# A change to a kernel

A Trainium2 kernel in raw Bass for eight cores. Each change is traced through the code before it is run; then its result is given, and at the end why.

## The inputs

From the reference program:

~~~python
D_MODEL = 1024
BATCH = 16
SEQ = 256
DEPTH = 1
DEC_BATCH = 2
DEC_SEQ = 1024
PAST_LEN = 256
GRID_W = 64
HEAD_DIM = 64
H_A = 8
H_B = 8
KV_B = 2
G_B = H_B // KV_B
W_A = H_A * HEAD_DIM
W_B = H_B * HEAD_DIM
KV_W_B = KV_B * HEAD_DIM
MIX_WIDTH = W_A + W_B
IN_WIDTH = 3 * W_A + W_B + 2 * KV_W_B
NA_ROWS = 8
NA_COLS = 16
SWA_WINDOW = 128
BLOCK = 128
D_FF = 2816
ROPE_THETA = 10000.0
EPS = 1e-6
NEG_INF = -1e30
def setup_inputs(seed: int = 0) -> dict:
    key = jax.random.key(seed)
    ks = jax.random.split(key, 24)
    nrm = lambda k, shape, s: jax.random.normal(k, shape, jnp.float32) * s
    gain = lambda k, shape: 1.0 + 0.01 * jax.random.normal(k, shape, jnp.float32)
    return {
        'x_prompt': nrm(ks[0], (BATCH, SEQ, D_MODEL), 1.0),
        'x_sample': nrm(ks[1], (DEC_BATCH, DEC_SEQ, D_MODEL), 1.0),
        'cache_a_k': nrm(ks[2], (DEC_BATCH, DEPTH, PAST_LEN, H_A, HEAD_DIM), 1.0),
        'cache_a_v': nrm(ks[3], (DEC_BATCH, DEPTH, PAST_LEN, H_A, HEAD_DIM), 1.0),
        'cache_b_k': nrm(ks[4], (DEC_BATCH, DEPTH, PAST_LEN, KV_B, HEAD_DIM), 1.0),
        'cache_b_v': nrm(ks[5], (DEC_BATCH, DEPTH, PAST_LEN, KV_B, HEAD_DIM), 1.0),
        'c': nrm(ks[6], (DEC_BATCH, D_MODEL), 1.0),
        'c_ctx': nrm(ks[7], (D_MODEL,), 1.0),
        'w_mod': nrm(ks[8], (DEPTH, D_MODEL, 6 * D_MODEL), 0.5 * D_MODEL ** -0.5),
        'b_mod': nrm(ks[9], (DEPTH, 6 * D_MODEL), 0.01),
        'g_mix_pre': gain(ks[10], (DEPTH, D_MODEL)),
        'g_mix_post': gain(ks[11], (DEPTH, D_MODEL)),
        'g_ffn_pre': gain(ks[12], (DEPTH, D_MODEL)),
        'g_ffn_post': gain(ks[13], (DEPTH, D_MODEL)),
        'w_in': nrm(ks[14], (DEPTH, D_MODEL, IN_WIDTH), D_MODEL ** -0.5),
        'rpb_a': nrm(ks[15], (DEPTH, H_A, 2 * NA_ROWS - 1, 2 * NA_COLS - 1), 0.1),
        'sink_b': nrm(ks[16], (DEPTH, KV_B, G_B), 0.5),
        'g_grp_a': gain(ks[17], (DEPTH, W_A)),
        'g_grp_b': gain(ks[18], (DEPTH, W_B)),
        'w_out': nrm(ks[19], (DEPTH, MIX_WIDTH, D_MODEL), MIX_WIDTH ** -0.5),
        'w_up': nrm(ks[20], (DEPTH, D_MODEL, 2 * D_FF), D_MODEL ** -0.5),
        'conv_w': nrm(ks[21], (DEPTH, 3, 2 * D_FF), 3 ** -0.5),
        'conv_b': nrm(ks[22], (DEPTH, 2 * D_FF), 0.01),
        'w_down': nrm(ks[23], (DEPTH, D_FF, D_MODEL), D_FF ** -0.5),
    }
~~~

## The kernel

This version passes the check below. Parts that the changes do not touch are left out, as marked.

~~~python
import numpy as np
import concourse.bass as bass
import concourse.mybir as mybir
from concourse.bass_utils import run_bass_kernel_spmd
F32 = mybir.dt.float32
BF16 = mybir.dt.bfloat16
AF = mybir.ActivationFunctionType
ALU = mybir.AluOpType
EPS = 1e-6
NEG = -30000.0
D = 1024
NW = 768
NO = 258
NKB = 514
DFF = 2816
NPAIR = 22
NWU = 14
NH2 = 772
HBW = 1161
SWW = 774
IN_SPECS = [
    ("xp", [512, D]), ("xw", [NW, D]), ("xh", [2, D]),
# ... lines 23 to 29 left out
OUT_SPECS = [
# ... lines 31 to 34 left out
class Sem:
    def __init__(self, nc, name, plan):
        self.h = nc.alloc_semaphore(name)
        self.name = name
        self.plan = plan
        self.n = 0
    def tick(self, key, n=1):
        self.n += n
        self.plan[(self.name, key)] = self.n
        return n
    def at(self, key):
        return self.plan[(self.name, key)] if self.plan["full"] else self.plan.get((self.name, key), 1)
class Eng:
    def __init__(self, e):
        self.e = e
        self.seen = {}
    def wait_ge(self, sem, key):
        v = sem.at(key)
        if self.seen.get(sem.name, 0) < v:
            self.e.wait_ge(sem.h, v)
            self.seen[sem.name] = v
class Arena:
    def __init__(self, nc, lo, hi):
        self.nc, self.pos, self.hi = nc, lo, hi
    def take(self, name, shape, dtype, align=32):
        size = int(np.prod(shape[1:])) * mybir.dt.size(dtype)
        t = self.nc.alloc_sbuf_tensor_at(name, list(shape), dtype, offset=self.pos)
        self.pos += (size + align - 1) // align * align
        assert self.pos <= self.hi, (name, self.pos, self.hi)
        return t
def h2col(t):
    return 128 * t + t // 2 + (1 if t >= 4 else 0)
PAIRS_O = [4, 5, 6, 7, 0, 1, 2, 3]
UNITS_O = [(i, part) for i in PAIRS_O for part in (("c0", "c1", "b1", "b2") if i >= 4 else ("c0", "c1", "u1", "u2", "u3"))]
NUP = 16
def oa_segs(part):
    return {
        "c0": (258, [("C", 0, 0, 258, 0)]),
        "c1": (258, [("C", 1, 0, 258, 0)]),
        "u1": (452, [("W", 0, 0, 129, 0), ("W", 1, 0, 257, 129), ("W", 5, 193, 258, 386), ("W", 5, 0, 1, 451)]),
        "u2": (451, [("W", 2, 0, 258, 0), ("W", 4, 65, 258, 258)]),
        "u3": (258, [("W", 3, 0, 258, 0)]),
        "b1": (388, [("B", 0, 0, 129, 0), ("B", 1, 0, 257, 129), ("X", 0, 0, 258, 386)]),
        "b2": (386, [("B", 2, 1, 258, 0), ("B", 3, 129, 258, 257)]),
    }[part]
def unit_of(u):
    return (u // 8, u % 8, None) if u < NUP else (2,) + UNITS_O[u - NUP]
def first_of_pair(u):
    return u < NUP or unit_of(u)[2] == "c0"
def last_of_pair(u):
    return u < NUP or unit_of(u)[2] in ("b2", "u3")
def pair_no(u):
    return u if u < NUP else NUP + PAIRS_O.index(unit_of(u)[1])
def group_no(n):
    return n // 4
def attn(lo, hi):
    out, late = [], []
    for u in range(lo, hi + 2):
        st = []
        if u < hi:
            st.append(("qk", u))
        if u - 2 >= lo:
            st.append(("pv", u - 2))
            if last_of_pair(u - 2):
                n = pair_no(u - 2)
                st.append(("fin", n))
                if n % 4 == 3:
                    late.append((len(out) + 1, ("gn", n // 4)))
        st += [x for k, x in late if k == len(out)]
        out.append(st)
    out.append([x for k, x in late if k == len(out)])
    return out
def norm(i):
    return [("nq", i), ("nr", i), ("nx", i)]
def schedule():
    s = norm(0) + [("nq", 1), ("nr", 1), ("nx", 1), ("tp", 0)] + norm(2) + [("tp", 1)] + norm(3) + [("tp", 2), ("tp", 3)]
    s += [("cm", 2), ("cm", 3), ("cm", 0), ("cm", 1), ("mod", 0, 0)]
    s += [("kv", t) for t in range(4)] + [("K", t) for t in range(4)]
    for c in range(4):
        s += [("qa", c), ("KT", c)]
    s += [("V", t) for t in range(4)]
    s += [("qb", 0), ("nq", 4), ("nq", 5), ("qb", 1), ("nr", 4), ("nr", 5), ("nx", 4), ("qb", 2), ("nx", 5), ("nq", 6), ("nq", 7), ("tp", 4), ("qb", 3)]
    rows_in = [[("tp", 5), ("nr", 6), ("nr", 7), ("nx", 6), ("nq", 8), ("nq", 9)], [("tp", 6), ("nx", 7), ("nr", 8), ("mod", 1, 0)],
               [("tp", 7), ("nx", 8), ("nr", 9)], [("tp", 8), ("nx", 9)], [("tp", 9), ("mod", 1, 1)]]
    wp = [("kaW", c, 0) for c in range(4)] + [("kaW", c, 1) for c in range(4)] + [("qbO", c) for c in range(4)]
    wp += [("kbW", 0), ("kbW", 1), ("vbW",), ("vx",)] + [("qaO", c) for c in range(4)] + [("vaW", t) for t in range(6)] + [("gt", 4), ("gt", 5)]
    pa = attn(0, NUP)
    done = 0
    for k, st in enumerate(pa):
        s += st
        if k < len(rows_in):
            s += rows_in[k]
        if k >= 2:
            upto = (k - 1) * len(wp) // (len(pa) - 2)
            s += wp[done:upto]
            done = upto
    more = {}
    for y in range(4):
        k = 6 + 8 * y
        for d, x in ((0, [("wo", y, 0)]), (4, [("wo", y, 1), ("cm", 6 + y)]), (6, [("rs", y)]), (7, [("res", y), ("nq", 10 + y)]), (9, [("nr", 10 + y)]),
                     (10, [("nx", 10 + y)]), (12, [("t2", y)])):
            more.setdefault(k + d, []).extend(x)
    oa = attn(NUP, NUP + len(UNITS_O))
    for k, st in enumerate(oa):
        s += st + more.pop(k, [])
    s += [("gt", 10), ("gt", 11)]
    for k in sorted(more):
        s += more[k]
    s += [("m2P",)]
    s += [("wo", 6, 0), ("wo", 6, 1), ("wo", 4, 0), ("res", 6), ("wo", 4, 1)] + norm(14) + [("wo", 5, 0), ("res", 4), ("wo", 5, 1)] + norm(15)
    s += [("up", 0), ("res", 5), ("t2", 6), ("up", 1)] + norm(16) + [("t2", 4), ("up", 2), ("t2", 5)]
    return s
SCHED = schedule()
UP_PP = [3, 0, 1, 2]
def bank_table():
    banks, before, owner = {}, {}, {}
    tn = pn = sn = an = 0
    for st in SCHED:
# ... lines 153 to 157 left out
        elif k == "KT" or k == "tp" and st[1] < 4:
            b = (2 + tn % 2,)
            tn += 1
        elif k in ("K", "kv", "qa", "V", "qb"):
            b = (4 + pn % 4,)
            pn += 1
        elif k in ("qk", "gn"):
# ... lines 165 to 187 left out
        before[st] = prev
    return banks, before, owner
BANKS, BEFORE, LAST_OWNER = bank_table()
def evict_table():
    ev, n = {}, 0
    for st in SCHED:
# ... lines 194 to 197 left out
        elif k in ("qaO", "kaW", "vbW", "vx", "vaW"):
# ... lines 199 to 203 left out
EV = evict_table()
ROPES = [st for st in SCHED if st[0] in ("qbO", "kbW")]
Y_OF_NORM = {10: 0, 11: 1, 12: 2, 13: 3, 14: 6, 15: 4, 16: 5}
NORM_OF_Y = {y: i for i, y in Y_OF_NORM.items()}
def emit(nc, plan):
    di = {n: nc.dram_tensor(n, list(sh), F32, kind="ExternalInput") for n, sh in IN_SPECS}
    do = {n: nc.dram_tensor(n, list(sh), F32, kind="ExternalOutput") for n, sh in OUT_SPECS}
    gscr = nc.dram_tensor("gscr", [2, 2, 2, 512], F32, kind="Internal")
    pp = [nc.alloc_psum_tensor("pp%d" % i, [128, 1024], F32) for i in range(4)]
    ps = [pp[i // 2].ap()[:, 512 * (i % 2):512 * (i % 2) + 512] for i in range(8)]
    psb = [pp[i // 2].ap().bitcast(BF16)[:, 1024 * (i % 2):1024 * (i % 2) + 1024] for i in range(8)]
    pe, act, dve, pool, sp = Eng(nc.tensor), Eng(nc.scalar), Eng(nc.vector), Eng(nc.gpsimd), Eng(nc.sync)
    def sem(name):
        return Sem(nc, name, plan)
    pe_tp, pe_cm, pe_pj, pe_qk, pe_pv, pe_gn, pe_wo, pe_up, pe_down = (
        sem("pe_" + x) for x in ("tp", "cm", "pj", "qk", "pv", "gn", "wo", "up", "down"))
    act_norm, act_ev, act_attn, act_y, act_ffn = (sem("act_" + x) for x in ("norm", "ev", "attn", "y", "ffn"))
    dve_norm, dve_ev, dve_attn, dve_y, dve_ffn = (sem("dve_" + x) for x in ("norm", "ev", "attn", "y", "ffn"))
    pool_cast, pool_rope, pool_sq, pool_gate, pool_a = (sem("pool_" + x) for x in ("cast", "rope", "sq", "gate", "a"))
    l_id, l_cst, l_rope, l_ckv, l_swm, l_wo, l_wd, l_xh = (sem("l_" + x) for x in ("id", "cst", "rope", "ckv", "swm", "wo", "wd", "xh"))
    l_xp = [sem("l_xp%d" % i) for i in range(4)]
    l_xw = [sem("l_xw%d" % i) for i in range(6)]
# ... lines 226 to 231 left out
    s_k, s_kv, s_v = sem("s_k"), sem("s_kv"), sem("s_v")
# ... lines 233 to 242 left out
    AB = keep.take("AB", [128, 2, 2, 16], F32)
    smN = keep.take("smN", [128, 4, 4], F32)
    smY = keep.take("smY", [128, 4, 4], F32)
    xP = keep.take("xP", [128, 4, D], F32)
    xO = keep.take("xO", [128, 2, D], F32)
    xH = keep.take("xH", [2, D], F32)
# ... lines 249 to 260 left out
    wo = wo_.take("wo", [128, 8, D], BF16)
# ... lines 262 to 266 left out
    QT_O = q.take("QT_O", [128, 8, NO], BF16)
    KT_W = q.take("KT_W", [128, 4, NW], BF16)
    KB_W = q.take("KB_W", [128, NKB], BF16, 64)
    V_W = q.take("V_W", [128, 6, 512], BF16)
    V_B = q.take("V_B", [128, 512], BF16)
    V_X = q.take("V_X", [128, 128], BF16)
    KT_C = q.take("KT_C", [128, 5, 256], BF16)
    V_C = q.take("V_C", [128, 2, 640], BF16)
# ... lines 275 to 277 left out
    PT = [a.take("PT%d" % i, [128, 2, 512], BF16) for i in range(4)]
    k_lo = a.pos
    OT = [a.take("OT%d" % i, [128, 4, NO], F32) for i in range(2)]
    g_ = Arena(nc, k_lo, a.pos)
    graw = g_.take("graw", [2, 2, 512], F32)
    ytmp2 = Arena(nc, k_lo + 4 * NO * 4, a.pos).take("ytmp2", [2, D], F32)
# ... lines 284 to 288 left out
    sq = a.take("sq", [128, 4, NO], BF16, 64)
# ... lines 290 to 293 left out
    ytmp = [a.take("ytmp%d" % i, [128, D], F32) for i in range(2)]
    yjunk = [a.take("yjunk%d" % i, [128, 512], BF16) for i in range(2)]
    xn_lo = a.pos
    xn = [a.take("xn%d" % i, [128, D], BF16) for i in range(2)]
# ... lines 298 to 305 left out
    stg_kv = kv_.take("stg_kv", [128, 4, 256], F32)
# ... lines 307 to 315 left out
    QT_P = p_.take("QT_P", [128, 8, 512], BF16)
    KT_P = p_.take("KT_P", [128, 5, 512], BF16)
    V_P = p_.take("V_P", [128, 4, 640], BF16)
# ... lines 319 to 323 left out
    HB = [hb_.take("HB%d" % i, [128, 2, HBW], BF16) for i in range(2)]
# ... lines 325 to 327 left out
    h2T = h2_.take("h2T", [128, 8, NH2], BF16)
    sw_ = Arena(nc, tail + 9344 + 12352, END)
    SWM = sw_.take("SWM", [128, SWW], BF16)
# ... lines 331 to 343 left out
    gcol = cst[:, 206:238].rearrange("p (w n) -> p w n", w=2)
    bcol = cst[:, 238:302].rearrange("p (w a n) -> p w a n", w=2, a=2)
    def on_act(i):
        return i < 4 or i < 10 and i % 2 == 0 or i > 14
    def norm_rows(i):
        if i < 4:
            return xP[:, i, :], 128
        if i < 10:
            t = i - 4
            return (xO[:, t - 2, :] if t in (2, 3) else xws[t if t < 2 else t - 2][:]), 128
        return y_rows(Y_OF_NORM[i])[0:2]
    def y_rows(y):
        if y < 4:
            return xP[:, y, :], 128, 0
        if y < 6:
            return xO[:, y - 4, :], 128, 1
        return xH[0:2, :], 2, 1
    wup_v = di["w_up"].ap()
    MOD_SLOT = {2: 0, 3: 1, 0: 2, 1: 3}
    def mod_slot(jc):
        return MOD_SLOT[jc] if jc < 4 else jc % 2
    def tensor_program():
        def bank_free(st):
            for p in BEFORE.get(st, []):
# ... lines 368 to 386 left out
                elif EV[p] == "act":
                    pe.wait_ge(act_ev, p)
                else:
                    pe.wait_ge(dve_ev, p)
        def transposes(st, i):
            p = norm_rows(i)[1]
            pe.wait_ge(l_id, "all")
            pe.wait_ge(dve_norm, ("xn", i))
            for kc in range(8):
                b, o = (BANKS[st][0], kc) if len(BANKS[st]) == 1 else (BANKS[st][kc % 2], kc // 2)
                ins = pe.e.transpose(out=psb[b][:, o * 128:o * 128 + p], in_=xn[i % 2][0:p, kc * 128:(kc + 1) * 128], identity=identb[0:p, 0:p])
            ins.then_inc(pe_tp.h, pe_tp.tick(st))
        def contract(pb, lhsT, rhs, first=None):
            for kc in range(8):
                if first is not None:
                    pe.wait_ge(first[kc], (first[8], kc))
                ins = pe.e.matmul(pb, lhsT=lhsT(kc), rhs=rhs(kc), start=(kc == 0), stop=(kc == 7))
            return ins
# ... lines 405 to 444 left out
        def condition(st):
            jc = st[1]
            pe.wait_ge(act_norm, "sT")
            pe.wait_ge(l_wm[mod_slot(jc)], jc)
            for ct in range(4):
                o = (jc % 2) * 8 + ct * 2
                for kc in range(8):
                    ins = pe.e.matmul(ps[BANKS[st][0]][:, o:o + 2], lhsT=wm[mod_slot(jc)][:, kc, ct * 128:(ct + 1) * 128], rhs=sT[:, kc, :],
                                      start=(kc == 0), stop=(kc == 7))
            ins.then_inc(pe_cm.h, pe_cm.tick(st))
        def gate(st):
            jc = st[1]
            pe.wait_ge(l_wm[mod_slot(jc)], jc)
            for kc in range(8):
                ins = pe.e.matmul(ps[BANKS[st][0]][0:2, :], lhsT=sT[:, kc, :], rhs=wm[mod_slot(jc)][:, kc, :], start=(kc == 0), stop=(kc == 7))
            ins.then_inc(pe_cm.h, pe_cm.tick(st))
        def scores(st):
# ... lines 462 to 465 left out
            if s < 2:
                if u == 0:
                    for t in range(4):
                        pe.wait_ge(act_ev if EV[("KT", t)] == "act" else dve_ev, ("KT", t))
                        pe.wait_ge(act_ev if EV[("qb", t)] == "act" else dve_ev, ("qb", t))
                for k2 in range(2):
                    for p in range(2):
                        lo = 64 * p
                        ins = pe.e.matmul(ps[b[p]][:, k2 * 256:(k2 + 1) * 256], lhsT=KT_P[lo:lo + 64, kc, s * 256 + k2 * 128:s * 256 + (k2 + 1) * 128],
                                          rhs=QT_P[lo:lo + 64, i, s * 256:(s + 1) * 256], start=True, stop=True)
                ins.then_inc(pe_qk.h, pe_qk.tick(u))
                return
            width, runs = oa_segs(part)
# ... lines 479 to 556 left out
        def up_part(u, lo, hi):
            g, gv = u // 2, u % 2
            pu = pp[UP_PP[u % 4]]
            for kc in range(8):
                ins = pe.e.matmul(pu[:, lo:hi], lhsT=wu[g % NWU][:, kc, gv, :], rhs=h2T[:, kc, lo:hi], start=(kc == 0), stop=(kc == 7))
            return ins
        for st in SCHED:
# ... lines 564 to 630 left out
    def y_banks(y):
        if y < 7:
            return [ps[BANKS[("wo", y, hf)][0]] for hf in range(2)]
        b = 2 * UP_PP[(y - 7) % 4]
        return [ps[b], ps[b + 1]]
# ... lines 636 to 665 left out
        if k == "vbW":
            return plain(V_B[:], pb[:, :])
        return plain(V_X[0:2, :], pb[0:2, 0:128])
    def h2_cols(y, kc):
        st = ("t2", y)
        src = psb[BANKS[st][kc % 2]][:, kc // 2 * 128:kc // 2 * 128 + (2 if y == 6 else 128)]
        return h2T[:, kc, 514:NH2:257] if y == 6 else h2T[:, kc, h2col(y):h2col(y) + 128], src
    def scalar_program():
        def scaled(o, i):
            return act.e.activation(out=o, in_=i, func=AF.Copy, scale=0.125)
        def plain(o, i):
            return act.e.activation(out=o, in_=i, func=AF.Copy)
        def norm_squares(i):
            rows_, p = norm_rows(i)
            sm = smN[0:p, i % 4, :]
            if i < 4:
                act.wait_ge(l_xp[i], "in")
            elif i < 10:
                act.wait_ge(l_xw[i - 4], "in")
            else:
                act.wait_ge(dve_y, ("x", Y_OF_NORM[i], 1))
            if i >= 4:
                act.wait_ge(dve_norm, ("xn", i - 4))
            act.e.activation(out=(junk_a if i < 10 else junk)[0:p, :], in_=rows_, func=AF.Square, accum_out=sm[:, 0:1]).then_inc(act_norm.h, act_norm.tick(("ssq", i)))
        def norm_root(i):
            p = norm_rows(i)[1]
            sm = smN[0:p, i % 4, :]
            act.wait_ge(dve_norm, "eps")
            act.wait_ge(act_norm if on_act(i) else dve_norm, ("ssq", i))
            if not on_act(i):
                act.wait_ge(dve_norm, ("xn", i - 4))
            act.e.activation(out=sm[:, 1:2], in_=sm[:, 0:1], func=AF.Ln, scale=1.0 / D, bias=epsb[0:p, 0:1]).then_inc(act_norm.h, act_norm.tick(("ln", i)))
            act.wait_ge(act_norm, ("ln", i))
            act.e.activation(out=sm[:, 1:2], in_=sm[:, 1:2], func=AF.Exp, scale=-0.5).then_inc(act_norm.h, act_norm.tick(("rstd", i)))
        def post_squares(y, hf, pe_sem, junk_):
            p = 2 if y == 6 else 128
            act.wait_ge(pe_sem, (y, hf))
            act.wait_ge(dve_y, ("x", PRIOR[y], 1))
            act.e.activation(out=junk_[hf][0:p, :], in_=y_banks(y)[hf][0:p, :], func=AF.Square,
                             accum_out=smY[0:p, y % 4, hf:hf + 1]).then_inc(act_y.h, act_y.tick(("ysq", y, hf)))
        def post_rstd(y):
            sm = smY[0:2 if y == 6 else 128, y % 4, :]
            act.wait_ge(dve_y, ("half", y))
            if y < 4:
                act.wait_ge(dve_y, ("ysq", y, 1))
            else:
                act.wait_ge(act_y, ("ysq", y, 1))
            act.e.activation(out=sm[:, 3:4], in_=sm[:, 1:2], func=AF.Ln, scale=1.0 / D, bias=sm[:, 2:3]).then_inc(act_y.h, act_y.tick(("yln", y)))
            act.wait_ge(act_y, ("yln", y))
            act.e.activation(out=sm[:, 3:4], in_=sm[:, 3:4], func=AF.Exp, scale=-0.5).then_inc(act_y.h, act_y.tick(("yrs", y)))
        act.wait_ge(l_cst, "all")
        act.e.activation(out=sT[:], in_=condT, func=AF.Silu).then_inc(act_norm.h, act_norm.tick("sT"))
        act.e.activation(out=esT[:], in_=sinkT, func=AF.Exp).then_inc(act_norm.h, act_norm.tick("es"))
        for st in SCHED:
            k = st[0]
# ... lines 721 to 737 left out
            elif k == "fin":
# ... lines 739 to 747 left out
                R = Rb[n % 2][:, 0:w]
# ... lines 749 to 768 left out
            elif k == "wo":
                if st[1] >= 4:
                    post_squares(st[1], st[2], pe_wo, yjunk)
                    if st[2] == 1:
                        post_rstd(st[1])
            elif k == "gt" and st[1] >= 10:
                act.wait_ge(pe_cm, st)
                act.e.activation(out=graw[:, st[1] % 2, :], in_=ps[BANKS[st][0]][0:2, :], func=AF.Copy).then_inc(act_norm.h, act_norm.tick(st))
            elif k == "t2" and st[1] >= 4:
                y = st[1]
                act.wait_ge(pe_tp, st)
                act.wait_ge(dve_norm, "AB1")
                for kc in range(1, 8, 2):
# ... lines 782 to 798 left out
    PRIOR = {4: 0, 5: 1, 6: 2, 7: 3, 8: 4, 9: 5, 10: 6, 11: 7, 12: 8}
    assert all(y - PRIOR[y] == 4 for y in PRIOR)
    def vector_program():
        def scaled(o, i):
            return dve.e.tensor_scalar_mul(out=o, in0=i, scalar1=0.125)
        def plain(o, i):
            return dve.e.tensor_copy(out=o, in_=i)
        def norm_squares(i):
            rows_, p = norm_rows(i)
            if i >= 10:
                dve.wait_ge(pool_rope, "end")
                dve.wait_ge(dve_y, ("x", Y_OF_NORM[i], 1))
            else:
                dve.wait_ge(l_xw[i - 4], "in")
            dve.wait_ge(act_norm, ("rstd", i - 4))
            dve.e.scalar_tensor_tensor(out=junk[0:p, :], in0=rows_, scalar=1.0, in1=rows_, op0=ALU.mult, op1=ALU.mult,
                                       accum_out=smN[0:p, i % 4, 0:1]).then_inc(dve_norm.h, dve_norm.tick(("ssq", i)))
        def norm_scale(i):
            rows_, p = norm_rows(i)
            dve.wait_ge(act_norm, ("rstd", i))
            if i >= 2:
                dve.wait_ge(pe_tp, ("tp", i - 2) if i - 2 < 10 else ("t2", Y_OF_NORM[i - 2]))
            dve.e.tensor_scalar_mul(out=xn[i % 2][0:p, :], in0=rows_, scalar1=smN[0:p, i % 4, 1:2]).then_inc(dve_norm.h, dve_norm.tick(("xn", i)))
        def modulate(dst, w, kc, rr):
            return dve.e.tensor_scalar(out=dst, in0=dst, scalar1=AB[:, w, 0, 2 * kc + rr:2 * kc + rr + 1],
                                       scalar2=AB[:, w, 1, 2 * kc + rr:2 * kc + rr + 1], op0=ALU.mult, op1=ALU.add)
        def scales(w):
            dve.wait_ge(dve_norm, ("cm", 6 * w + 3))
            dve.e.scalar_tensor_tensor(out=AB[:, w, 0, :], in0=AB[:, w, 0, :], scalar=1.0, in1=gcol[:, w, :],
                                       op0=ALU.add, op1=ALU.mult).then_inc(dve_norm.h, dve_norm.tick("AB%d" % w))
        def post_gate(y, hf, yt):
            p, rr = (y_rows(y) if y < 7 else y_rows(y - 7))[1:3]
            which, sl = 0 if y < 7 else 1, slice(hf * 512, (hf + 1) * 512)
            sm, bank = smY[0:p, y % 4, :], y_banks(y)[hf][0:p, :]
            half = lambda: dve.e.tensor_scalar(out=sm[:, 2:3], in0=sm[:, 0:1], scalar1=1.0 / D, scalar2=EPS, op0=ALU.mult,
                                               op1=ALU.add).then_inc(dve_y.h, dve_y.tick(("half", y)))
            if y < 4:
                dve.wait_ge(l_gate[0], "all")
                dve.wait_ge(pe_wo, (y, hf))
                dve.e.tensor_copy(out=yt[0:p, sl], in_=bank).then_inc(dve_y.h, dve_y.tick(("yfree", y, hf)))
                dve.wait_ge(dve_y, ("yfree", y, hf))
                dve.e.scalar_tensor_tensor(out=yjunk[hf][0:p, :], in0=yt[0:p, sl], scalar=1.0, in1=yt[0:p, sl], op0=ALU.mult, op1=ALU.mult,
                                           accum_out=sm[:, hf:hf + 1]).then_inc(dve_y.h, dve_y.tick(("ysq", y, hf)))
                dve.wait_ge(dve_y, ("ysq", y, hf))
                if hf == 0:
                    half()
                dve.e.tensor_tensor(out=yt[0:p, sl], in0=yt[0:p, sl], in1=Gbc[0:p, rr, sl], op=ALU.mult).then_inc(dve_y.h, dve_y.tick(("yst", y) if hf else ("yst0", y)))
                return
            dve.wait_ge(act_y, ("ysq", y, hf))
            if hf == 0:
                half()
            dve.wait_ge(l_gate[which], "all")
            dve.e.tensor_tensor(out=yt[0:p, sl], in0=bank, in1=Gbc[0:p, rr, sl], op=ALU.mult).then_inc(dve_y.h, dve_y.tick(("yst", y) if hf else ("yst0", y)))
            plan[("dve_y", ("yfree", y, hf))] = dve_y.n
        def post_add(y, yt):
            rows_, p = y_rows(y if y < 7 else y - 7)[0:2]
            if y == 6:
                dve.wait_ge(l_xh, "in")
            dve.wait_ge(act_y, ("yrs", y))
            dve.wait_ge(dve_y, ("yst", y))
            for h in range(2):
                sl = slice(h * 512, (h + 1) * 512)
                dve.e.scalar_tensor_tensor(out=rows_[:, sl], in0=yt[0:p, sl], scalar=smY[0:p, y % 4, 3:4], in1=rows_[:, sl],
                                           op0=ALU.mult, op1=ALU.add).then_inc(dve_y.h, dve_y.tick(("x", y, h)))
        dve.e.memset(ones64[:], 1.0)
        dve.e.memset(onesb[:], 1.0)
        dve.e.memset(V_X[:], 0.0)
        dve.e.memset(epsb[:], EPS).then_inc(dve_norm.h, dve_norm.tick("eps"))
        for st in SCHED:
            k = st[0]
            if k == "nq":
                if not on_act(st[1]):
                    norm_squares(st[1])
            elif k == "nx":
                norm_scale(st[1])
            elif EV.get(st) == "dve":
                if k == "vx":
                    dve.wait_ge(dve_norm, "eps")
                evict(dve, st, scaled, plain).then_inc(dve_ev.h, dve_ev.tick(st))
            elif k == "cm":
                jc = st[1]
# ... lines 880 to 955 left out
            elif k == "wo":
                post_gate(st[1], st[2], ytmp2 if st[1] == 6 else ytmp[st[1] % 2])
            elif k == "res":
                post_add(st[1], ytmp2 if st[1] == 6 else ytmp[st[1] % 2])
            elif k == "m2P":
                dve.wait_ge(dve_norm, "AB1")
                dve.wait_ge(dve_norm, ("cm", 7))
                for t in range(4):
                    dve.wait_ge(act_ev if EV[("t2", t)] == "act" else dve_ev, ("t2", t))
                dve.e.memset(h2T[:, :, 256:514:257], 0.0)
                for kc in range(8):
                    ins = modulate(h2T[:, kc, 0:514].rearrange("p (s n) -> p s n", s=2)[:, :, 0:256], 1, kc, 0)
                ins.then_inc(dve_norm.h, dve_norm.tick("h2P"))
            elif k == "t2" and st[1] >= 4:
                y = st[1]
                dve.wait_ge(pe_tp, st)
                for kc in range(0, 8, 2):
                    dst, src = h2_cols(y, kc)
# ... lines 974 to 995 left out
    def gpsimd_program():
        def rows_4k(t, n):
            return t[:].rearrange("p (k j) n -> p k (j n)", j=n)
        def load_mod(jc):
            slot = mod_slot(jc)
            pool.e.dma_start(out=rows_4k(wm[slot], 2), in_=di["w_mod"].ap()[jc].rearrange("k p n -> p k n")).then_inc(l_wm[slot].h, l_wm[slot].tick(jc, 16))
        def load_w(k, src):
            pool.e.dma_start(out=rows_4k(w_s[k], 4 if k == "kv" else 2), in_=src.rearrange("k p n -> p k n")).then_inc(l_w[k].h, l_w[k].tick("all", 16))
        def load_hb(i):
            pool.e.dma_start(out=HB[i % 2][:].rearrange("p h n -> p (h n)"), in_=di["nabias"].ap()[i]).then_inc(l_hb[i % 2].h, l_hb[i % 2].tick(i, 16))
        def load_up(g):
            pool.e.dma_start(out=wu[g % NWU][:].rearrange("p k v n -> p (k v n)"), in_=wup_v[g]).then_inc(l_wu[g % NWU].h, l_wu[g % NWU].tick(g, 16))
        def load_down(k):
            pool.e.dma_start(out=wd[:, 2 * k:2 * k + 2, :].rearrange("p g n -> p (g n)"), in_=di["w_down"].ap()[k]).then_inc(l_wd.h, l_wd.tick("all", 16))
        pool.e.dma_start(out=identb[:], in_=di["ident"].ap()).then_inc(l_id.h, l_id.tick("all", 16))
        for jc in (2, 3, 0, 1):
# ... lines 1012 to 1017 left out
        for t in range(6):
            pool.e.dma_start(out=xO[:, t - 2, :] if t in (2, 3) else xws[t if t < 2 else t - 2][:],
                             in_=di["xw"].ap()[t * 128:(t + 1) * 128, :]).then_inc(l_xw[t].h, l_xw[t].tick("in", 16))
        nwu = 0
        for st in SCHED:
            k = st[0]
            if k in ("K", "kv", "V"):
# ... lines 1025 to 1031 left out
                else:
                    pool.e.tensor_copy(out=V_P[:, t, 512:640], in_=src[:, 128:256])
                    ins = pool.e.tensor_copy(out=kbf[t][:, 512:640], in_=src[:, 0:128])
                ins.then_inc(pool_cast.h, pool_cast.tick(st))
            elif st == ("tp", 9):
                pool.wait_ge(pe_tp, ("tp", 8))
                load_mod(4)
                load_mod(5)
                pool.e.dma_start(out=KT_C[:].rearrange("p c n -> p (c n)"), in_=di["ckt"].ap().rearrange("p c n -> p (c n)")).then_inc(l_ckv.h, l_ckv.tick("k", 16))
                pool.e.dma_start(out=V_C[:].rearrange("p c n -> p (c n)"), in_=di["cv"].ap().rearrange("p c n -> p (c n)")).then_inc(l_ckv.h, l_ckv.tick("all", 16))
            elif st == ("qaO", 3):
                pool.wait_ge(pe_pj, st)
                pool.e.dma_start(out=wo[:], in_=di["w_out"].ap().rearrange("c p n -> p c n")).then_inc(l_wo.h, l_wo.tick("all", 16))
                pool.wait_ge(pe_pj, ("KT", 3))
                pool.e.dma_start(out=SWM[:], in_=di["swmask"].ap()).then_inc(l_swm.h, l_swm.tick("all", 16))
            elif k == "gt" and st[1] < 6 or k == "cm" and st[1] >= 6:
                pool.wait_ge(pe_cm, st)
                load_mod(st[1] + 2)
            elif k in ("qbO", "kbW"):
# ... lines 1051 to 1061 left out
            elif k == "fin":
# ... lines 1063 to 1067 left out
                o_ = OT[n // 4 % 2][:, n % 4, 0:w]
                pool.e.tensor_tensor(out=sq[:, n % 4, 0:w], in0=o_, in1=o_, op=ALU.mult).then_inc(pool_sq.h, pool_sq.tick(n))
                if n == NUP - 1:
                    pool.wait_ge(pe_pv, NUP - 1)
                    load_hb(0)
                    load_hb(1)
                if n >= NUP + 2:
                    pool.wait_ge(pe_pj, LAST_PROJ)
                    for _ in range(2):
                        if nwu < 10:
                            load_up(nwu)
                            nwu += 1
                if n >= NUP + 4 and n < NUP + 6:
                    i = n - NUP - 4
                    pool.wait_ge(pe_qk, NUP + UNITS_O.index((i, "u3")))
                    load_hb(i + 2)
            elif k == "gt" and st[1] >= 10:
                hf = st[1] % 2
                pool.wait_ge(l_bg[1], "all")
                pool.wait_ge(act_norm, st)
                pool.e.tensor_tensor(out=graw[:, hf, :], in0=graw[:, hf, :], in1=bg[1][:, hf, 0, :], op=ALU.add).then_inc(pool_gate.h, pool_gate.tick(("sum", st[1])))
                pool.wait_ge(pool_gate, ("sum", st[1]))
                pool.e.tensor_tensor(out=bg[1][:, hf, 0, :], in0=graw[:, hf, :], in1=bg[1][:, hf, 1, :], op=ALU.mult).then_inc(pool_gate.h, pool_gate.tick(("gate", st[1])))
            elif st == ("wo", 5, 1):
                while nwu < 10:
                    load_up(nwu)
                    nwu += 1
# ... lines 1095 to 1106 left out
    LAST_PROJ = [st for st in SCHED if st[0] in ("qaO", "kaW", "qbO", "kbW", "vbW", "vx", "vaW")][-1]
    def sync_program():
        def load_x(dst, src, sem_):
            sp.e.dma_start(out=dst, in_=src).then_inc(sem_.h, sem_.tick("in", 16))
        sp.e.dma_start(out=cst[:], in_=di["cst"].ap()).then_inc(l_cst.h, l_cst.tick("all", 16))
        for t in range(4):
            load_x(xP[:, t, :], di["xp"].ap()[t * 128:(t + 1) * 128, :], l_xp[t])
        sp.e.dma_start(out=bg[0][:].rearrange("r h b n -> r (h b n)"), in_=di["gateb"].ap()[0]).then_inc(l_bg[0].h, l_bg[0].tick("all", 16))
        load_x(xH[:], di["xh"].ap(), l_xh)
        for st in SCHED:
            k = st[0]
            if k in ("K", "kv", "V"):
                ts = slice(st[1] * 128, (st[1] + 1) * 128)
                sp.wait_ge(act_ev if EV[st] == "act" else dve_ev, st)
                if k == "kv":
                    sp.e.dma_start(out=do["nbk"].ap()[ts, :], in_=stg_kv[:, st[1], 0:128]).then_inc(s_kv.h, s_kv.tick((st, "k"), 16))
                    sp.e.dma_start(out=do["nbv"].ap()[ts, :], in_=stg_kv[:, st[1], 128:256]).then_inc(s_kv.h, s_kv.tick("all", 16))
                elif k == "K":
                    sp.e.dma_start(out=do["nak"].ap()[ts, :], in_=stg_k[:, st[1], :]).then_inc(s_k.h, s_k.tick("all", 16))
                else:
                    sp.e.dma_start(out=do["nav"].ap()[ts, :], in_=stg_v[:, st[1], :]).then_inc(s_v.h, s_v.tick("all", 16))
            elif st == ("mod", 1, 1):
                sp.wait_ge(pe_tp, ("tp", 9))
                sp.wait_ge(dve_norm, ("ssq", 9))
                sp.e.dma_start(out=rope_q[:].rearrange("p t n -> p (t n)"), in_=di["ropeq"].ap()).then_inc(l_rope.h, l_rope.tick("q", 16))
                sp.e.dma_start(out=rope_k[:].rearrange("p t n -> p (t n)"), in_=di["ropek"].ap()).then_inc(l_rope.h, l_rope.tick("all", 16))
            elif k == "gt":
                w = st[1] // 6
# ... lines 1135 to 1158 left out
def build_program():
    plan = {"full": False}
    emit(bass.Bass("TRN2", target_bir_lowering=False), plan)
    plan["full"] = True
    nc = bass.Bass("TRN2", target_bir_lowering=False)
    emit(nc, plan)
    return nc
def _window(j):
    if j in (1, 2):
        rows = [4 * j - 4 + k for k in range(12)]
    elif j == 0:
        rows = [4, 5, 6, 7, 0, 1, 2, 3, 4, 5, 6, 7]
    else:
        rows = [8, 9, 10, 11, 12, 13, 14, 15, 8, 9, 10, 11]
    win = np.concatenate([64 * r + np.arange(64) for r in rows])
    if j >= 2:
        win[752:768] = 64 * (4 * j - 5) + np.arange(48, 64)
    return win
# ... lines 1177 to 1213 left out
def _rope(pos):
    inv = (1.0 / (10000.0 ** (np.arange(16, dtype=np.float32) / 16))).astype(np.float32)
    cos = np.zeros((64, len(pos)), np.float32)
    sin = np.zeros((64, len(pos)), np.float32)
    for d in range(64):
        ang = ((pos // 64 if d < 32 else pos % 64).astype(np.float32) * inv[d % 16]).astype(np.float32)
        cos[d] = np.cos(ang)
        sin[d] = np.sin(ang) * (-1.0 if d % 32 < 16 else 1.0)
    return np.stack([np.concatenate([cos, cos], 0), np.concatenate([sin, sin], 0)], 1)
_CACHE = {}
def kernel(x_prompt, x_sample, cache_a_k, cache_a_v, cache_b_k, cache_b_v, c, c_ctx,
# ... lines 1225 to 1260 left out
    for core in range(8):
        b, j = core // 4, core % 4
        xs = x_sample[b]
        halo = np.zeros((2, D), np.float32)
# ... lines 1265 to 1277 left out
        cv = np.concatenate([f(np.asarray(cache_a_v)[b, 0]).reshape(256, 512), f(np.asarray(cache_b_v)[b, 0]).reshape(256, 128)], 1)
# ... lines 1279 to 1290 left out
    res = run_bass_kernel_spmd(nc, in_maps, core_ids=list(range(8)))
    R = res.results
# ... lines 1293 to 1296 left out
    nbk = np.concatenate([R[i]["nbk"].reshape(2, 1, 256, 2, 64) for i in range(8)], 0)
    nbv = np.concatenate([R[i]["nbv"].reshape(2, 1, 256, 2, 64) for i in range(8)], 0)
# ... lines 1299 to 1301 left out
~~~

## The check

Each version is built for the chip and then run in the instruction-level simulator with its race detector on. The run must end, and the outputs must be finite and agree with the reference within bounds. A version can fail by a data race, a semaphore race, a deadlock, NaN or inf, wrong values, a read of memory that it has not written, or a refusal by the build. The simulator fills memory that was never written with NaN and refuses most reads of bytes that still belong to an earlier tile.

## Change 1, to the kernel above

~~~diff
--- before.py
+++ after.py
@@ -113,36 +113,36 @@
     for c in range(4):
         s += [("qa", c), ("KT", c)]
     s += [("V", t) for t in range(4)]
-    s += [("qb", 0), ("nq", 4), ("nq", 5), ("qb", 1), ("nr", 4), ("nr", 5), ("nx", 4), ("qb", 2), ("nx", 5), ("nq", 6), ("nq", 7), ("tp", 4), ("qb", 3)]
-    rows_in = [[("tp", 5), ("nr", 6), ("nr", 7), ("nx", 6), ("nq", 8), ("nq", 9)], [("tp", 6), ("nx", 7), ("nr", 8), ("mod", 1, 0)],
-               [("tp", 7), ("nx", 8), ("nr", 9)], [("tp", 8), ("nx", 9)], [("tp", 9), ("mod", 1, 1)]]
-    wp = [("kaW", c, 0) for c in range(4)] + [("kaW", c, 1) for c in range(4)] + [("qbO", c) for c in range(4)]
-    wp += [("kbW", 0), ("kbW", 1), ("vbW",), ("vx",)] + [("qaO", c) for c in range(4)] + [("vaW", t) for t in range(6)] + [("gt", 4), ("gt", 5)]
+    more = {k: [("qb", k)] for k in range(4)}
+    for j in range(6):
+        for d, x in ((1, ("nq", 4 + j)), (2, ("nr", 4 + j)), (3, ("nx", 4 + j)), (4, ("tp", 4 + j))):
+            more.setdefault(j + d, []).insert(0, x)
+    more[6].append(("mod", 1, 0))
+    more[9].append(("mod", 1, 1))
+    wp = [("kaW", c, 0) for c in range(4)] + [("gt", 4)] + [("kaW", c, 1) for c in range(4)] + [("gt", 5)] + [("qaO", c) for c in range(4)]
+    wp += [("qbO", c) for c in range(4)] + [("kbW", 0), ("kbW", 1), ("vbW",), ("cm", 6), ("vx",)]
+    wp += [("vaW", t) for t in range(3)] + [("cm", 7)] + [("vaW", t) for t in range(3, 6)]
     pa = attn(0, NUP)
     done = 0
     for k, st in enumerate(pa):
-        s += st
-        if k < len(rows_in):
-            s += rows_in[k]
-        if k >= 2:
-            upto = (k - 1) * len(wp) // (len(pa) - 2)
+        s += st + more.get(k, [])
+        if k >= 7:
+            upto = (k - 6) * len(wp) // (len(pa) - 7)
             s += wp[done:upto]
             done = upto
-    more = {}
+    more = {2: [("cm", 8)], 9: [("cm", 9)]}
     for y in range(4):
-        k = 6 + 8 * y
-        for d, x in ((0, [("wo", y, 0)]), (4, [("wo", y, 1), ("cm", 6 + y)]), (6, [("rs", y)]), (7, [("res", y), ("nq", 10 + y)]), (9, [("nr", 10 + y)]),
-                     (10, [("nx", 10 + y)]), (12, [("t2", y)])):
+        k = 4 + 8 * y
+        for d, x in ((0, [("wo", y, 0)]), (4, [("wo", y, 1)]), (6, [("rs", y)]), (7, [("res", y), ("nq", 10 + y)]), (9, [("nr", 10 + y)]),
+                     (10, [("nx", 10 + y)]), (12, [("t2", y)] + ([("m2P", 0)] if y == 1 else []))):
             more.setdefault(k + d, []).extend(x)
     oa = attn(NUP, NUP + len(UNITS_O))
-    for k, st in enumerate(oa):
+    for k, st in enumerate(oa[:-1]):
         s += st + more.pop(k, [])
-    s += [("gt", 10), ("gt", 11)]
-    for k in sorted(more):
-        s += more[k]
-    s += [("m2P",)]
-    s += [("wo", 6, 0), ("wo", 6, 1), ("wo", 4, 0), ("res", 6), ("wo", 4, 1)] + norm(14) + [("wo", 5, 0), ("res", 4), ("wo", 5, 1)] + norm(15)
-    s += [("up", 0), ("res", 5), ("t2", 6), ("up", 1)] + norm(16) + [("t2", 4), ("up", 2), ("t2", 5)]
+    assert sorted(more) == [len(oa) - 1, len(oa) + 1], more
+    s += more[len(oa) - 1] + [("gt", 10)] + more[len(oa) + 1] + [("gt", 11)] + oa[-1] + [("m2P", 1)]
+    s += [("wo", 6, 0), ("wo", 6, 1), ("wo", 4, 0), ("wo", 4, 1), ("rs", 6), ("res", 6), ("wo", 5, 0), ("rs", 4), ("res", 4), ("nq", 14), ("wo", 5, 1)]
+    s += [("nr", 14), ("nx", 14), ("nq", 15), ("rs", 5), ("nr", 15), ("nx", 15), ("up", 0), ("res", 5), ("t2", 6), ("nq", 16), ("nr", 16), ("nx", 16), ("up", 1), ("t2", 4), ("up", 2), ("t2", 5)]
     return s
 SCHED = schedule()
 UP_PP = [3, 0, 1, 2]
@@ -158,7 +158,7 @@
         elif k == "KT" or k == "tp" and st[1] < 4:
             b = (2 + tn % 2,)
             tn += 1
-        elif k in ("K", "kv", "qa", "V", "qb"):
+        elif k in ("K", "kv", "qa", "V"):
             b = (4 + pn % 4,)
             pn += 1
         elif k in ("qk", "gn"):
@@ -219,7 +219,7 @@
         sem("pe_" + x) for x in ("tp", "cm", "pj", "qk", "pv", "gn", "wo", "up", "down"))
     act_norm, act_ev, act_attn, act_y, act_ffn = (sem("act_" + x) for x in ("norm", "ev", "attn", "y", "ffn"))
     dve_norm, dve_ev, dve_attn, dve_y, dve_ffn = (sem("dve_" + x) for x in ("norm", "ev", "attn", "y", "ffn"))
-    pool_cast, pool_rope, pool_sq, pool_gate, pool_a = (sem("pool_" + x) for x in ("cast", "rope", "sq", "gate", "a"))
+    pool_cast, pool_rope, pool_sq, pool_gate, pool_halo, pool_a = (sem("pool_" + x) for x in ("cast", "rope", "sq", "gate", "halo", "a"))
     l_id, l_cst, l_rope, l_ckv, l_swm, l_wo, l_wd, l_xh = (sem("l_" + x) for x in ("id", "cst", "rope", "ckv", "swm", "wo", "wd", "xh"))
     l_xp = [sem("l_xp%d" % i) for i in range(4)]
     l_xw = [sem("l_xw%d" % i) for i in range(6)]
@@ -344,7 +344,7 @@
     gcol = cst[:, 206:238].rearrange("p (w n) -> p w n", w=2)
     bcol = cst[:, 238:302].rearrange("p (w a n) -> p w a n", w=2, a=2)
     def on_act(i):
-        return i < 4 or i < 10 and i % 2 == 0 or i > 14
+        return i < 4 or i < 10 and i % 2 == 0 or i > 13
     def norm_rows(i):
         if i < 4:
             return xP[:, i, :], 128
@@ -391,7 +391,10 @@
         def transposes(st, i):
             p = norm_rows(i)[1]
             pe.wait_ge(l_id, "all")
-            pe.wait_ge(dve_norm, ("xn", i))
+            if i == 14:
+                pe.wait_ge(pool_halo, "xn")
+            else:
+                pe.wait_ge(dve_norm, ("xn", i))
             for kc in range(8):
                 b, o = (BANKS[st][0], kc) if len(BANKS[st]) == 1 else (BANKS[st][kc % 2], kc // 2)
                 ins = pe.e.transpose(out=psb[b][:, o * 128:o * 128 + p], in_=xn[i % 2][0:p, kc * 128:(kc + 1) * 128], identity=identb[0:p, 0:p])
@@ -467,7 +470,8 @@
                 if u == 0:
                     for t in range(4):
                         pe.wait_ge(act_ev if EV[("KT", t)] == "act" else dve_ev, ("KT", t))
-                        pe.wait_ge(act_ev if EV[("qb", t)] == "act" else dve_ev, ("qb", t))
+                if 4 <= u < 8:
+                    pe.wait_ge(act_ev if EV[("qb", i - 4)] == "act" else dve_ev, ("qb", i - 4))
                 for k2 in range(2):
                     for p in range(2):
                         lo = 64 * p
@@ -666,6 +670,11 @@
         if k == "vbW":
             return plain(V_B[:], pb[:, :])
         return plain(V_X[0:2, :], pb[0:2, 0:128])
+    def x_there(eng, y):
+        if y == 6:
+            eng.wait_ge(pool_halo, "x")
+        else:
+            eng.wait_ge(dve_y, ("x", y, 1))
     def h2_cols(y, kc):
         st = ("t2", y)
         src = psb[BANKS[st][kc % 2]][:, kc // 2 * 128:kc // 2 * 128 + (2 if y == 6 else 128)]
@@ -683,7 +692,7 @@
             elif i < 10:
                 act.wait_ge(l_xw[i - 4], "in")
             else:
-                act.wait_ge(dve_y, ("x", Y_OF_NORM[i], 1))
+                x_there(act, Y_OF_NORM[i])
             if i >= 4:
                 act.wait_ge(dve_norm, ("xn", i - 4))
             act.e.activation(out=(junk_a if i < 10 else junk)[0:p, :], in_=rows_, func=AF.Square, accum_out=sm[:, 0:1]).then_inc(act_norm.h, act_norm.tick(("ssq", i)))
@@ -700,7 +709,7 @@
         def post_squares(y, hf, pe_sem, junk_):
             p = 2 if y == 6 else 128
             act.wait_ge(pe_sem, (y, hf))
-            act.wait_ge(dve_y, ("x", PRIOR[y], 1))
+            x_there(act, PRIOR[y])
             act.e.activation(out=junk_[hf][0:p, :], in_=y_banks(y)[hf][0:p, :], func=AF.Square,
                              accum_out=smY[0:p, y % 4, hf:hf + 1]).then_inc(act_y.h, act_y.tick(("ysq", y, hf)))
         def post_rstd(y):
@@ -713,6 +722,8 @@
             act.e.activation(out=sm[:, 3:4], in_=sm[:, 1:2], func=AF.Ln, scale=1.0 / D, bias=sm[:, 2:3]).then_inc(act_y.h, act_y.tick(("yln", y)))
             act.wait_ge(act_y, ("yln", y))
             act.e.activation(out=sm[:, 3:4], in_=sm[:, 3:4], func=AF.Exp, scale=-0.5).then_inc(act_y.h, act_y.tick(("yrs", y)))
+        for t in (1, 3):
+            act.e.dma_start(out=xP[:, t, :], in_=di["xp"].ap()[t * 128:(t + 1) * 128, :]).then_inc(l_xp[t].h, l_xp[t].tick("in", 16))
         act.wait_ge(l_cst, "all")
         act.e.activation(out=sT[:], in_=condT, func=AF.Silu).then_inc(act_norm.h, act_norm.tick("sT"))
         act.e.activation(out=esT[:], in_=sinkT, func=AF.Exp).then_inc(act_norm.h, act_norm.tick("es"))
@@ -769,8 +780,6 @@
             elif k == "wo":
                 if st[1] >= 4:
                     post_squares(st[1], st[2], pe_wo, yjunk)
-                    if st[2] == 1:
-                        post_rstd(st[1])
             elif k == "gt" and st[1] >= 10:
                 act.wait_ge(pe_cm, st)
                 act.e.activation(out=graw[:, st[1] % 2, :], in_=ps[BANKS[st][0]][0:2, :], func=AF.Copy).then_inc(act_norm.h, act_norm.tick(st))
@@ -852,8 +861,6 @@
             plan[("dve_y", ("yfree", y, hf))] = dve_y.n
         def post_add(y, yt):
             rows_, p = y_rows(y if y < 7 else y - 7)[0:2]
-            if y == 6:
-                dve.wait_ge(l_xh, "in")
             dve.wait_ge(act_y, ("yrs", y))
             dve.wait_ge(dve_y, ("yst", y))
             for h in range(2):
@@ -870,7 +877,8 @@
                 if not on_act(st[1]):
                     norm_squares(st[1])
             elif k == "nx":
-                norm_scale(st[1])
+                if st[1] != 14:
+                    norm_scale(st[1])
             elif EV.get(st) == "dve":
                 if k == "vx":
                     dve.wait_ge(dve_norm, "eps")
@@ -956,15 +964,17 @@
             elif k == "wo":
                 post_gate(st[1], st[2], ytmp2 if st[1] == 6 else ytmp[st[1] % 2])
             elif k == "res":
-                post_add(st[1], ytmp2 if st[1] == 6 else ytmp[st[1] % 2])
+                if st[1] != 6:
+                    post_add(st[1], ytmp[st[1] % 2])
             elif k == "m2P":
+                p = st[1]
                 dve.wait_ge(dve_norm, "AB1")
                 dve.wait_ge(dve_norm, ("cm", 7))
-                for t in range(4):
+                for t in (2 * p, 2 * p + 1):
                     dve.wait_ge(act_ev if EV[("t2", t)] == "act" else dve_ev, ("t2", t))
-                dve.e.memset(h2T[:, :, 256:514:257], 0.0)
+                dve.e.memset(h2T[:, :, 257 * p + 256:257 * p + 257], 0.0)
                 for kc in range(8):
-                    ins = modulate(h2T[:, kc, 0:514].rearrange("p (s n) -> p s n", s=2)[:, :, 0:256], 1, kc, 0)
+                    ins = modulate(h2T[:, kc, 257 * p:257 * p + 256], 1, kc, 0)
                 ins.then_inc(dve_norm.h, dve_norm.tick("h2P"))
             elif k == "t2" and st[1] >= 4:
                 y = st[1]
@@ -1018,6 +1028,11 @@
         for t in range(6):
             pool.e.dma_start(out=xO[:, t - 2, :] if t in (2, 3) else xws[t if t < 2 else t - 2][:],
                              in_=di["xw"].ap()[t * 128:(t + 1) * 128, :]).then_inc(l_xw[t].h, l_xw[t].tick("in", 16))
+        for jc in (4, 5):
+            pool.wait_ge(pe_cm, ("cm", jc - 2))
+            load_mod(jc)
+        pool.e.dma_start(out=KT_C[:].rearrange("p c n -> p (c n)"), in_=di["ckt"].ap().rearrange("p c n -> p (c n)")).then_inc(l_ckv.h, l_ckv.tick("k", 16))
+        pool.e.dma_start(out=V_C[:].rearrange("p c n -> p (c n)"), in_=di["cv"].ap().rearrange("p c n -> p (c n)")).then_inc(l_ckv.h, l_ckv.tick("all", 16))
         nwu = 0
         for st in SCHED:
             k = st[0]
@@ -1033,17 +1048,15 @@
                     pool.e.tensor_copy(out=V_P[:, t, 512:640], in_=src[:, 128:256])
                     ins = pool.e.tensor_copy(out=kbf[t][:, 512:640], in_=src[:, 0:128])
                 ins.then_inc(pool_cast.h, pool_cast.tick(st))
-            elif st == ("tp", 9):
-                pool.wait_ge(pe_tp, ("tp", 8))
-                load_mod(4)
-                load_mod(5)
-                pool.e.dma_start(out=KT_C[:].rearrange("p c n -> p (c n)"), in_=di["ckt"].ap().rearrange("p c n -> p (c n)")).then_inc(l_ckv.h, l_ckv.tick("k", 16))
-                pool.e.dma_start(out=V_C[:].rearrange("p c n -> p (c n)"), in_=di["cv"].ap().rearrange("p c n -> p (c n)")).then_inc(l_ckv.h, l_ckv.tick("all", 16))
             elif st == ("qaO", 3):
                 pool.wait_ge(pe_pj, st)
                 pool.e.dma_start(out=wo[:], in_=di["w_out"].ap().rearrange("c p n -> p c n")).then_inc(l_wo.h, l_wo.tick("all", 16))
+            elif st == ("qk", 0):
                 pool.wait_ge(pe_pj, ("KT", 3))
                 pool.e.dma_start(out=SWM[:], in_=di["swmask"].ap()).then_inc(l_swm.h, l_swm.tick("all", 16))
+            elif k == "qk" and st[1] >= NUP and unit_of(st[1])[1:] in ((0, "u3"), (1, "u3")):
+                pool.wait_ge(pe_qk, st[1])
+                load_hb(unit_of(st[1])[1] + 2)
             elif k == "gt" and st[1] < 6 or k == "cm" and st[1] >= 6:
                 pool.wait_ge(pe_cm, st)
                 load_mod(st[1] + 2)
@@ -1068,19 +1081,14 @@
                 o_ = OT[n // 4 % 2][:, n % 4, 0:w]
                 pool.e.tensor_tensor(out=sq[:, n % 4, 0:w], in0=o_, in1=o_, op=ALU.mult).then_inc(pool_sq.h, pool_sq.tick(n))
                 if n == NUP - 1:
-                    pool.wait_ge(pe_pv, NUP - 1)
+                    pool.wait_ge(pe_qk, NUP - 1)
                     load_hb(0)
                     load_hb(1)
-                if n >= NUP + 2:
+                if n in (NUP + 2, NUP + 3, NUP + 5, NUP + 6, NUP + 7):
                     pool.wait_ge(pe_pj, LAST_PROJ)
                     for _ in range(2):
-                        if nwu < 10:
-                            load_up(nwu)
-                            nwu += 1
-                if n >= NUP + 4 and n < NUP + 6:
-                    i = n - NUP - 4
-                    pool.wait_ge(pe_qk, NUP + UNITS_O.index((i, "u3")))
-                    load_hb(i + 2)
+                        load_up(nwu)
+                        nwu += 1
             elif k == "gt" and st[1] >= 10:
                 hf = st[1] % 2
                 pool.wait_ge(l_bg[1], "all")
@@ -1088,6 +1096,18 @@
                 pool.e.tensor_tensor(out=graw[:, hf, :], in0=graw[:, hf, :], in1=bg[1][:, hf, 0, :], op=ALU.add).then_inc(pool_gate.h, pool_gate.tick(("sum", st[1])))
                 pool.wait_ge(pool_gate, ("sum", st[1]))
                 pool.e.tensor_tensor(out=bg[1][:, hf, 0, :], in0=graw[:, hf, :], in1=bg[1][:, hf, 1, :], op=ALU.mult).then_inc(pool_gate.h, pool_gate.tick(("gate", st[1])))
+            elif st == ("res", 6):
+                pool.wait_ge(l_xh, "in")
+                pool.wait_ge(act_y, ("yrs", 6))
+                pool.wait_ge(dve_y, ("yst", 6))
+                pool.e.tensor_scalar_mul(out=ytmp2[:], in0=ytmp2[:], scalar1=smY[0:2, 2, 3:4]).then_inc(pool_halo.h, pool_halo.tick("t"))
+                pool.wait_ge(pool_halo, "t")
+                pool.e.tensor_tensor(out=xH[:], in0=xH[:], in1=ytmp2[:], op=ALU.add).then_inc(pool_halo.h, pool_halo.tick("x"))
+            elif st == ("nx", 14):
+                pool.wait_ge(pool_halo, "x")
+                pool.wait_ge(act_norm, ("rstd", 14))
+                pool.wait_ge(pe_tp, ("t2", Y_OF_NORM[12]))
+                pool.e.tensor_scalar_mul(out=xn[0][0:2, :], in0=xH[:], scalar1=smN[0:2, 14 % 4, 1:2]).then_inc(pool_halo.h, pool_halo.tick("xn"))
             elif st == ("wo", 5, 1):
                 while nwu < 10:
                     load_up(nwu)
@@ -1109,22 +1129,25 @@
         def load_x(dst, src, sem_):
             sp.e.dma_start(out=dst, in_=src).then_inc(sem_.h, sem_.tick("in", 16))
         sp.e.dma_start(out=cst[:], in_=di["cst"].ap()).then_inc(l_cst.h, l_cst.tick("all", 16))
-        for t in range(4):
+        for t in (0, 2):
             load_x(xP[:, t, :], di["xp"].ap()[t * 128:(t + 1) * 128, :], l_xp[t])
         sp.e.dma_start(out=bg[0][:].rearrange("r h b n -> r (h b n)"), in_=di["gateb"].ap()[0]).then_inc(l_bg[0].h, l_bg[0].tick("all", 16))
         load_x(xH[:], di["xh"].ap(), l_xh)
         for st in SCHED:
             k = st[0]
-            if k in ("K", "kv", "V"):
+            if k in ("K", "V"):
                 ts = slice(st[1] * 128, (st[1] + 1) * 128)
                 sp.wait_ge(act_ev if EV[st] == "act" else dve_ev, st)
-                if k == "kv":
-                    sp.e.dma_start(out=do["nbk"].ap()[ts, :], in_=stg_kv[:, st[1], 0:128]).then_inc(s_kv.h, s_kv.tick((st, "k"), 16))
-                    sp.e.dma_start(out=do["nbv"].ap()[ts, :], in_=stg_kv[:, st[1], 128:256]).then_inc(s_kv.h, s_kv.tick("all", 16))
-                elif k == "K":
+                if k == "K":
                     sp.e.dma_start(out=do["nak"].ap()[ts, :], in_=stg_k[:, st[1], :]).then_inc(s_k.h, s_k.tick("all", 16))
                 else:
                     sp.e.dma_start(out=do["nav"].ap()[ts, :], in_=stg_v[:, st[1], :]).then_inc(s_v.h, s_v.tick("all", 16))
+                if st == ("V", 3):
+                    for t in range(4):
+                        ts = slice(t * 128, (t + 1) * 128)
+                        sp.wait_ge(act_ev if EV[("kv", t)] == "act" else dve_ev, ("kv", t))
+                        sp.e.dma_start(out=do["nbk"].ap()[ts, :], in_=stg_kv[:, t, 0:128]).then_inc(s_kv.h, s_kv.tick(("k", t), 16))
+                        sp.e.dma_start(out=do["nbv"].ap()[ts, :], in_=stg_kv[:, t, 128:256]).then_inc(s_kv.h, s_kv.tick("all", 16))
             elif st == ("mod", 1, 1):
                 sp.wait_ge(pe_tp, ("tp", 9))
                 sp.wait_ge(dve_norm, ("ssq", 9))
~~~

### Trace

1. Hunks in order.
 - Schedule: `qb` and norms 4 to 9 move into the prompt attention steps; `wp` is reordered with gates 4/5 and cm 6/7 inside; cm 8/9 move early; `wo` starts at step 4; m2P is split; the tail is reordered with `rs` for 4 to 6.
 - `bank_table`: `qb` leaves the 4-to-7 rotation.
 - New semaphore `pool_halo`; `on_act(14)` becomes true.
 - `transposes`, `x_there`, squares and `nx 14` use `pool_halo`.
 - `scores`: qb waits move to u 4 to 7.
 - ACT issues the xP 1 and 3 loads.
 - m2P handles one sequence per call.
 - Pool: mod 4/5, KT_C and V_C load early; SWM loads at qk 0; `load_hb` waits change; the fins at which load_up runs change; halo arithmetic is added.
 - SP: the nbk/nbv stores follow V 3.

2. Does the new schedule lose a stage? `pa` has 19 entries. `more` for the prompt has keys 0 to 9: j=0 gives nq 4 at 1 and tp 4 at 4; j=5 gives tp 9 at 9. Key 4 reads nq7, nr6, nx5, tp4. mod(1,0) follows tp 6 at key 6, and mod(1,1) follows tp 9 at key 9. `wp` has 30 entries; k=7 takes 2, k=8 reaches 5 and k=9 reaches 7. The second half, `("kaW", c, 1)`, starts at index 5 and so follows mod(1,1). The last k=18 gives 12*30//12 = 30. Nothing is dropped.

3. `oa` has 36 units, hence 38 steps plus one, 39. For y=3, k=28 gives keys up to 38 and 40. The loop over `oa[:-1]` pops 0 to 37, leaving 38 and 40, which is exactly the assertion. The gn of group 5 sits in `oa[-1]`, before wo 6.

4. Are the norm buffers still protected? xn has two slots. nx 6 at step 5 waits tp 4, placed at step 4; nx 7 at step 6 waits tp 5. smN slots repeat every four: nq 8 on ACT waits xn 4, and nq 9 on DVE waits rstd 5 after its own xn 5. No wait points at a later stage.

5. Removing the qb waits at u=0 could expose QT_P chunks 0 to 3, which come from `qa`. Banks close this: the rotation order is kv, K, qa, V, four each, so V t takes the bank of qa t, and the PE's `bank_free` before V t waits qa t's eviction. PE therefore has all four qa before qk 0. Units 4 to 7 wait qb 0 to 3, placed at steps 0 to 3; units 12 to 15 inherit those waits.

6. Which bank does `qb` get now? Its branch is among the left-out lines of `bank_table`, which this diff leaves unaltered; the printed lines do not show it, and no fault follows from them.

7. Mod slots: load 4 goes into slot 0 after cm 2, its previous reader, and load 5 into slot 1 after cm 3. gt 4 then releases load 6, gt 5 load 7, cm 6 load 8, cm 7 load 9, cm 8 load 10 and cm 9 load 11. Each `l_wm` has one load in flight, so the shared-semaphore hazard in the Trainium skill's DMA page is not met. Pool waits inline, but PE needs only earlier schedule entries, so no cycle forms.

8. KT_C and V_C now load without tp 8. What occupied those bytes before is partly left out; the printed takes in `q` show separate addresses for them, with no overlay declared.

9. HB: does `pe_qk` for unit 15 replace `pe_pv`? The printed order in `p_` is QT_P 8192 bytes, KT_P 5120, V_P 5120. HB needs 2*4644 = 9288 bytes. If `p_` starts at `tail`, HB covers QT_P and the start of KT_P, both read by qk, while V_P starts at 13312. SWM at tail+21696 then falls past V_P, consistent with its KT 3 wait. The base lines are left out, so this is a consistency check.

10. The later `load_hb` calls wait on the same u3 score units as before. Pool waits inside a qk stage before the next fin, and qk needs no sq of that fin. load_up: five values of n times two gives exactly 10 groups.

11. wo loads after qaO 3, which now precedes qbO and kbW. The kaW uses still come before it; what wo overlays is left out. Likewise gates 4 and 5 now run at k=8 and k=10, while OT is live; the printed graw writes are only for `st[1] >= 10`, and the DVE code for the early gates is left out.

12. gt 10 and 11 precede gn 5. graw is 2*512*4 = 4096 bytes inside OT[0], 4128 bytes. Group 5 uses OT[1], and group 4 ended at step 18. ACT has meanwhile waited on DVE's ysq 3 at step 34, so OT[0] is finished.

13. Halo chain. DVE writes ytmp2 and ticks yst 6; ACT ticks yrs 6 at `("rs", 6)`. Pool waits both plus l_xh, multiplies, waits "t", adds into xH and ticks "x". ACT squares 14 wait "x", then rstd 14. Pool nx 14 waits rstd 14 and t2 of y=2, the last reader of xn[0]. PE t2 6 waits "xn"; norm 16 waits t2 6 before rewriting xn[0]. Operands are all SBUF fp32, and Pool touches no PSUM. The same-engine read after write has a semaphore, as the GPSIMD page of the Trainium skill requires.

14. `junk` on ACT for norm 14: DVE last wrote it in ssq 13, and ACT waited that in nr 13. smY slot 2 is reused by y=10, whose squares wait `x_there(6)`, so column 3 is read first.

15. m2P: p=0 clears column 256 and modulates 0 to 255 after t2 0 and 1; p=1 clears 513 and modulates 257 to 512 after t2 2 and 3. h2col gives 0, 128, 257, 385, matching. AB1 follows cm 9 at step 9, before step 24. "h2P" ticks twice, but `tensor_program` reads the first build's final value, so PE's wait covers both halves.

16. ACT loads of xP 1 and 3 tick their own `l_xp`, each with one increment of 16. The nbk/nbv stores wait for their kv evictions; "all" remains the last tick.

17. Every printed access closes. The riskiest new access is Pool's xn[0] write for the halo, closed by `pool.wait_ge(pe_tp, ("t2", Y_OF_NORM[12]))` and read behind `pe.wait_ge(pool_halo, "xn")`. The residual risk lies in unprinted overlays, chiefly wo, KT_C and the early gates; a miss there would surface as a data race. The forecast is a pass.

Verdict before the run: it passes the check (chance of passing: 69 in 100).

### Result

The version failed with a data race.

~~~text
RaceCondition: Single-core race (core 0)
WRITE(yjunk0_109) without proper synchronization with prior op WRITE(yjunk0_109) which is Activation instruction #188, but this WRITE is only synchronized with Activation instructions through #187.
Prior Instruction I-3446 : ACT Activation out=[dt.bfloat16@yjunk0_109_set:[[512, 2], [1, 512]], dt.float32@smY_52_set+8:[[16, 2], [1, 1]]] in=[dt.float32@pp3_set:[[1024, 2], [1, 512]], 0, 1, 0] func=ActivationFunctionType.Square  update:S[act_y]++1
Current Instruction I-3450 : ACT Activation out=[dt.bfloat16@yjunk0_109_set:[[512, 128], [1, 512]], dt.float32@smY_52_set:[[16, 128], [1, 1]]] in=[dt.float32@pp0_set:[[1024, 128], [1, 512]], 0, 1, 0] func=ActivationFunctionType.Square  update:S[act_y]++1
~~~

## Trying a fix

Both operations are ACT squares writing `yjunk0`. The prior one has two partitions, `smY_52_set+8` and `pp3`: y=6, hf=0. The current one has 128 partitions, `smY_52_set` and `pp0`: y=4, hf=0. ACT is known complete only through #187, one short of #188. Formerly `if st[2] == 1: post_rstd(st[1])` ran after wo 6,1 and its wait on ysq 6,1 covered both junk writes. The change removed that call and placed `("rs", 6)` after wo 4,0 and wo 4,1, so nothing orders y=4 behind y=6. Half 1 has the same slip on `yjunk1`. For y=5, the yln 6 wait (if, as is likely, the left-out rs branch calls `post_rstd`) already lies behind ysq 4,1. A repair can wait for y=6's square of the same half; doing so before y=4's squares keeps the late `rs`.

~~~diff
--- before.py
+++ after.py
@@ -780,4 +780,6 @@
             elif k == "wo":
                 if st[1] >= 4:
+                    if st[1] == 4:
+                        act.wait_ge(act_y, ("ysq", 6, st[2]))
                     post_squares(st[1], st[2], pe_wo, yjunk)
             elif k == "gt" and st[1] >= 10:
~~~

Each half of y=4 now waits for the tick of y=6's square in the same junk buffer. That tick is issued earlier on ACT, so no deadlock arises and no count changes. The rest of the printed tail closes: y=5, norms 14 to 16 and the halo have waits. The risk is a fault hidden behind this one, chiefly a later user of the bytes of `ytmp2` that still waits on DVE where Pool is now the last user. A pass is more likely than not. Chance of passing: 70 in 100.

The patched version passed the check.

The run confirms that the square race is gone and that no later fault stops the check; the patched version was not run on a chip. The added wait is real order on `act_y`, so the patch cures the fault. ACT may not start a y=4 square before y=6's square of that half ends; the late `rs` stays. Leaving y=5 without a wait rests on a guess at the left-out `rs` branch, which the pass fits. No further place to mend shows.

## Why change 1 failed

The deciding rule is the check's: on ACT, as between engines, a second write of the same bytes needs a wait or an explicit drain that covers the first. Before the change, the wait inside `post_rstd(6)` supplied it, although that wait was there for the sums in `smY`, not for `yjunk`.

On a chip, not run: nothing printed reads `yjunk` back after these squares, and the Trainium skill's PSUM page calls ScalarE's queue strict FIFO. Corrupted output is therefore unlikely, but that does not settle overlapping writes of two ACTIVATEs.

The trace in hindsight. No step visited `yjunk`. Step 14 came nearest: it checked `junk` for norm 14 and `smY` slot 2 for y=10, but never the output operand `out=junk_[hf][0:p, :]` of `post_squares`. Step 1 listed "`rs` for 4 to 6" without listing the waits that left with `post_rstd(st[1])`. Setting the new tail beside the deleted `if st[2] == 1:` lines would have shown it: the printed waits of the y=4 squares, on `pe_sem` and `x_there(act, PRIOR[y])`, cover no recent `act_y` count.

Step 17's "Every printed access closes" was therefore false, and its guess that a race would come from unprinted overlays pointed at the wrong place.

Step 12 is loose: ACT's wait for ysq 3 shows that DVE has progressed, but the step quotes no line tying it to group 4's last use of `OT[0]`. The patched version leaves that code unchanged. Step 13's "Operands are all SBUF fp32" is also false: the output `xn[0]` of Pool's `nx 14` is taken as BF16, though the failure does not turn on it. Its claim that the GPSIMD page requires the wait between the two Pool instructions is also wrong: the page asks for one where a different Q7 core wrote the partitions read, and here both instructions work on the same two partitions, which lie with one core. The wait still gives the check its order.

To carry over. When a change moves a call that waits on its own engine's semaphore, list which scratch outputs that wait also ordered, and check that before each later write of the same junk buffer on that engine some wait, direct or through another engine, still covers the earlier write.
